# A change to a kernel

A Trainium2 kernel in Tile. Each change is traced through the code before it is run; then its result is given, and at the end why.

## The inputs

From the reference program:

~~~python
D_MODEL = 1024
BATCH = 1
SEQ = 256
DEPTH = 1
N_MEM = 256
NORM_EPS = 1e-6
NEG_INF = -1e30
MIX_WIDTH = D_MODEL
MOBA_WIDTH = MIX_WIDTH // 2
RET_WIDTH = MIX_WIDTH - MOBA_WIDTH
MOBA_HEAD_DIM = 64
MOBA_HEADS = MOBA_WIDTH // MOBA_HEAD_DIM
MOBA_BLOCK = 256
MOBA_TOPK = 3
MOBA_Q_BLOCK = 32
ROPE_THETA = 500000.0
ROPE_DIM = MOBA_HEAD_DIM // 4
RET_HEADS = 4
RET_V_DIM = RET_WIDTH // RET_HEADS
RET_QK_DIM = RET_V_DIM // 2
RET_CHUNK = 128
RET_THETA = 10000.0
CROSS_HEADS = 4
CROSS_HEAD_DIM = D_MODEL // CROSS_HEADS
D_FF = -(-8 * D_MODEL // (3 * 256)) * 256
W_MQ = MOBA_WIDTH
W_MK = MOBA_WIDTH
W_MV = MOBA_WIDTH
W_RQ = RET_HEADS * RET_QK_DIM
W_RK = RET_HEADS * RET_QK_DIM
W_RV = RET_WIDTH
W_RG = RET_WIDTH
IN_PROJ_WIDTH = W_MQ + W_MK + W_MV + W_RQ + W_RK + W_RV + W_RG
kernel_name = "hymba_moba_retnet_sandwich_layer"
_drawn_inputs = setup_inputs
def setup_inputs(seed: int = 0) -> dict:
    key = jax.random.key(seed)
    ks = jax.random.split(key, 16)
    def w(k, shape, fan_in):
        return jax.random.normal(k, shape, jnp.float32) * (fan_in ** -0.5)
    def gain(k):
        return 1.0 + 0.05 * jax.random.normal(k, (DEPTH, D_MODEL), jnp.float32)
    return {
        "x": jax.random.normal(ks[0], (BATCH, SEQ, D_MODEL), jnp.float32),
        "mem": jax.random.normal(ks[1], (BATCH, N_MEM, D_MODEL), jnp.float32),
        "g_pre_mix": gain(ks[2]),
        "w_in": w(ks[3], (DEPTH, D_MODEL, IN_PROJ_WIDTH), D_MODEL),
        "w_out": w(ks[4], (DEPTH, MIX_WIDTH, D_MODEL), MIX_WIDTH),
        "g_post_mix": gain(ks[5]),
        "g_pre_cross": gain(ks[6]),
        "g_mem": gain(ks[7]),
        "w_cq": w(ks[8], (DEPTH, D_MODEL, D_MODEL), D_MODEL),
        "w_ckv": w(ks[9], (DEPTH, D_MODEL, 2 * D_MODEL), D_MODEL),
        "w_co": w(ks[10], (DEPTH, D_MODEL, D_MODEL), D_MODEL),
        "g_post_cross": gain(ks[11]),
        "g_pre_ffn": gain(ks[12]),
        "w_gate_up": w(ks[13], (DEPTH, D_MODEL, 2 * D_FF), D_MODEL),
        "w_down": w(ks[14], (DEPTH, D_FF, D_MODEL), D_FF),
        "g_post_ffn": gain(ks[15]),
    }
def setup_inputs(seed=0):
    import zlib
    import numpy as np
    out = dict(_drawn_inputs(seed))
    spreads = {}
    factors = {}
    for name, (base, spread) in spreads.items():
        noise = np.random.default_rng([zlib.crc32(name.encode()), seed]).standard_normal(out[name].shape)
        drawn = base * np.exp(spread * noise) if base else spread * noise
        out[name] = __import__('jax').numpy.asarray(drawn.astype(out[name].dtype))
    for name, factor in factors.items():
        out[name] = (out[name] * factor).astype(out[name].dtype)
    return out
~~~

## The kernel

This version passes the check below. Parts that the changes do not touch are left out, as marked.

~~~python
from contextlib import ExitStack
import concourse.bass as bass
import concourse.tile as tile
from concourse import mybir
from concourse._compat import with_exitstack
F32 = mybir.dt.float32
F32R = mybir.dt.float32r
BF16 = mybir.dt.bfloat16
AF = mybir.ActivationFunctionType
ALU = mybir.AluOpType
AX = mybir.AxisListType
P = 128
D = 1024
EPS = 1e-6
MOBA_HEADS = 8
RET_HEADS = 4
CROSS_HEADS = 4
RING = 9
RAW = 6
FFN_Q = 64
HOMES = {1: ('kT', 'ret', 'qv', '21'), 2: ('qv', 'kT', 'ret', '21'), 3: ('qv', 'kT', 'ret', '21'), 4: ('kT', 'qv', 'ret', '12')}
SEVEN = tuple(HOMES)
ON_CHIP = (3, 4, 2, 1)
HOME_LOADS = "late-pool"
USE = 'r20 r21 d0 1:1 d1 1:2 1:5 d2 1:6 1:3 d3 1:7 d20 1:4 2:1 d21 2:2 d4 2:5 2:6 2:3 2:7 d5 2:4 3:1 3:2 d7 d9 d6 d8 3:5 3:6 3:3 3:7 d10 3:4 d11 d12 d13 d14 4:1 4:5 4:2 4:6 4:3 4:7 d15 4:4'.split()
SPLIT = 'r20 r21 d0 1:1 1:2 d1 1:5 d2 1:3 1:6 d3 1:7 1:4 d20 2:1 2:2 d4 d21 2:5 2:3 2:6 2:4 2:7 d5 3:2 3:1 d7 d6 d9 d8 3:5 3:3 3:6 3:4 3:7 d10 d12 d11 d14 d13 4:1 4:2 4:5 4:6 4:3 d15 4:7 4:4'.split()
DOWN_END = (16, 17, 18, 19)
FIRST_OUT = (0, 512, 768, 1024)
LAST_OUT = (0, 768, 1024)
ROW_TILES = tuple(int(what[1:]) for what in USE if what[0] == "r")
ROWS_AT = FFN_Q + 8
SEVEN_AT = ROWS_AT + 2 * len(ROW_TILES)
DOWN_AT = SEVEN_AT + 8 * len(SEVEN)
WAIT = {
    "cpb0": 2, "cpb1": 1, "cpv0": 7, "cpv1": 1, "cu0": 3, "cu1": 4, "ex_c0": 2, "ex_c1": 1, "ex_m00": 0,
    "ex_m10": 0, "ex_m11": 5, "f0_0": 8, "f0_1": 5, "g_add": 1, "g_silu": 5, "gate0": 3, "gate1": 6,
    "gp1": 5, "gp2": 0, "k_add": 0, "k_hl": 3, "lag": 2, "ret": 9, "low": 6, "mq": 0, "mb": 0, "mrow": 4, "ms": 21, "mst": 5,
    "nm_c0": 6, "nm_c1": 7, "nm_m00": 5, "nm_m10": 5, "nm_m11": 5, "pace": 58, "pv1": 2, "q_hl": 1, "ro0": 7,
    "ro1": 8, "rope_k0": 4, "rope_k1": 10, "rope_q0": 5, "rope_q1": 8, "rope_r0": 4, "rope_r1": 9, "rs": 0,
    "sc_c0": 0, "sc_c1": 0, "u0": 4, "u1": 3, "u2": 2, "u_add": 4, "u_mul": 4, "u_hl": 4, "xa_cross0": 0, "xa_cross1": 1,
    "xa_mix0": 8, "xa_mix1": 4, "near": 18, "now": 5, "sum": 3, "ts": 2, "ts0": 1, "ts1": 3, "s_silu": 4, "s_t0": 4, "s_mul": 1, "s_t1": 1, "xd": 4, "xh_cross0": 1, "xh_cross1": 1, "xh_mix0": 2, "xh_mix1": 2, "xn0": 2, "xn1": 2, "hold0": 1, "hold": 2, "hold_low": 3,
    "xs": 11, "fg0": 4, "fg1": 0, "xw_cross0": 4, "xw_cross1": 3, "xw_mix0": 4, "xw_mix1": 0,
}
WARM = 9
EARLY = 4
C_ID, C_MASK, C_MCOS, C_MSIN, C_RCOS, C_RSIN, C_DEC, C_END = 0, 128, 384, 416, 448, 576, 704, 1728
@with_exitstack
def tile_hybrid_layer(
    ctx: ExitStack,
    tc: tile.TileContext,
    gx: bass.AP,
    memT: bass.AP,
    x: bass.AP,
    mem: bass.AP,
    gpost: bass.AP,
    consts: bass.AP,
    weights: bass.AP,
    out: bass.AP,
):
    nc = tc.nc
    ctx.enter_context(tc.manual_schedule())
    cpool = ctx.enter_context(tc.tile_pool(name="cpool", bufs=1))
    hlp = ctx.enter_context(tc.tile_pool(name="hlp", bufs=RING))
    rawp = ctx.enter_context(tc.tile_pool(name="rawp", bufs=RAW))
    stp = ctx.enter_context(tc.tile_pool(name="stp", bufs=1))
    t2k = ctx.enter_context(tc.tile_pool(name="t2k", bufs=7))
    p4 = ctx.enter_context(tc.tile_pool(name="p4", bufs=2))
    pt4 = ctx.enter_context(tc.tile_pool(name="pt4", bufs=3))
    actp = ctx.enter_context(tc.tile_pool(name="actp", bufs=1))
    sm = ctx.enter_context(tc.tile_pool(name="sm", bufs=12))
    psS = ctx.enter_context(tc.tile_pool(name="psS", bufs=1, space=bass.MemoryType.PSUM))
    psB = ctx.enter_context(tc.tile_pool(name="psB", bufs=3, space=bass.MemoryType.PSUM))
    psC = ctx.enter_context(tc.tile_pool(name="psC", bufs=1, space=bass.MemoryType.PSUM))
    def tok(t):
        return slice(t * P, (t + 1) * P)
    def tmp2k(name):
        return t2k.tile([P, 512], F32, tag="t2k", name=name)
    def small(name):
        return sm.tile([P, 8], F32, tag="sm", name=name)
    turn = [0]
    def accS(name, slot=None):
        if slot is None:
            slot = turn[0]
            turn[0] = (slot + 1) % 4
        return psS.tile([P, 512], F32, tag=f"S{slot}", name=name)
    def accB(name):
        return psB.tile([P, 512], F32, tag="B", name=name)
    def accC(name):
        return psC.tile([P, 4, P], F32, tag="C", name=name)
    cst = cpool.tile([P, C_DEC], F32, tag="cst", name="cst")
    xg = cpool.tile([P, 288], F32, tag="xg", name="xg")
    gp = xg[:, 0:32].rearrange("p (g k) -> p g k", g=4)
    x_sb = cpool.tile([P, 2, D], F32, tag="x", name="x_sb")
    junk = cpool.tile([P, D], BF16, tag="junk", name="junk")
    mhalf = cpool.tile([P, 8], F32, tag="mhalf", name="mhalf")
    ident = cst[:, C_ID:C_ID + P]
    mcos = cst[:, C_MCOS:C_MCOS + 32].rearrange("p (t d) -> p t d", t=2)
    msin = cst[:, C_MSIN:C_MSIN + 32].rearrange("p (t d) -> p t d", t=2)
    rcos = cst[:, C_RCOS:C_RCOS + 128].rearrange("p (t d) -> p t d", t=2)
    rsin = cst[:, C_RSIN:C_RSIN + 128].rearrange("p (t d) -> p t d", t=2)
    T = {}
    rstd = {}
    emitted = set()
    def need(*keys):
        missing = [k for k in keys if k not in emitted]
        assert not missing, missing
    def st_tile(name, tag):
        T[f"{name}_k"] = stp.tile([P, 8, 512], F32R, tag=tag, name=name)
        T[name] = T[f"{name}_k"].rearrange("p k (s m) -> p s k m", s=2)
    raws, hls = {}, {}
    items = [("w", q) for q in range(FFN_Q)]
    queue = []
    sums = {}
    def load_home(engine, g, home, part, w):
        if part == 0:
            sums[(g, home)] = actp.tile([P, 2, D], F32, tag=home, name=f"sum_{home}{g}")
        engine.dma_start(sums[(g, home)][:, part, :], weights[w])
    def load_weight():
        if not queue:
            return
        q = queue.pop(0)
        kind, w = items[q][:2]
        if kind == "w":
            raws[q] = rawp.tile([P, D], F32, tag="raw", name=f"raw{q}")
            nc.sync.dma_start(raws[q], weights[w])
        else:
            for key in firsts[q]:
                if key[:2] not in follows:
                    load_home(nc.sync, *key)
            load_weight()
    homes = {}
    ringed = []
    split_at = {}
    ret_kept = [1000, 1000]
    beside = {}
    firsts, follows, released = {}, {}, {}
    def free_home(q, i):
        if len(ringed) < RING or last_use[ringed[-RING]] + WAIT["lag"] <= i:
            return "hl"
        if q >= FFN_Q and ("oT", 7, 1) in emitted:
            for tag in ("qv", "kT", "ret") if q < FFN_Q + 8 else ("ret",) if not ret_kept[0] - WAIT["ret"] < q <= ret_kept[1] else ():
                if tag not in homes or last_use[homes[tag]] + WAIT["lag"] <= i:
                    return tag
        return None
    def split_weight(q, parts=1, home="hl"):
        kind = items[q][0]
        if kind == "w":
            raw = raws.pop(q)
        else:
            g, tag, part = items[q][2:5]
            raw = sums[(g, tag)][:, part, :]
        if home == "hl":
            ringed.append(q)
            h = hlp.tile([P, 2, D], F32R, tag="hl", name=f"hl{q}")
        else:
            homes[home] = q
            h = actp.tile([P, 2, D], F32R, tag=home, name=f"hl{q}")
        w = D // parts
        for i in range(parts):
            n = slice(i * w, (i + 1) * w)
            nc.scalar.activation(h[:, 0, n], raw[:, n], AF.Copy)
            nc.vector.tensor_tensor(out=h[:, 1, n], in0=raw[:, n], in1=h[:, 0, n].bitcast(F32), op=ALU.subtract)
        hls[q] = h
        split_at[q] = step_no[0]
        if kind != "w":
            plus, more = items[q][5:7]
            if plus is not None:
                nc.vector.tensor_tensor(out=raw, in0=raw, in1=sums[(g, plus)][:, part, :], op=ALU.add)
            if more is not None:
                nc.gpsimd.dma_start(raw, weights[more], accum_op=ALU.add)
            for key in released.get(q, ()):
                load_home(nc.gpsimd if HOME_LOADS == "late-pool" else nc.sync, *key)
        if kind == "w":
            load_weight()
    def inv_rms(key, ss0, ss1=None, n=1):
        v = small(f"v_{key}")
        if ss1 is None:
            nc.vector.tensor_scalar(v[:, :n], ss0, EPS, None, op0=ALU.add)
        else:
            nc.vector.tensor_scalar(v[:, :n], ss0, ss1, EPS, op0=ALU.add, op1=ALU.add)
        r = cpool.tile([P, 8], F32, tag=f"r_{key}", name=f"r_{key}")
        nc.gpsimd.tensor_tensor(out=r[:, :n], in0=v[:, :n], in1=mhalf[:, :n], op=ALU.pow)
        rstd[key] = r
        return r
    def mean_square(dst, src, n):
        nc.scalar.activation(junk[:, :n], src, AF.Square, scale=1.0 / 32.0, accum_out=dst)
    def gain_split(name, g, src, k):
        dst, cols = T[name], slice(0, 256)
        emitted.update(((name, k, 0), (name, k, 1)))
        nc.scalar.activation(dst[:, 0, k, cols], src, AF.Copy, scale=gp[:, g, k:k + 1])
        nc.vector.scalar_tensor_tensor(dst[:, 1, k, cols], src, gp[:, g, k:k + 1], dst[:, 0, k, cols].bitcast(F32),
                                       op0=ALU.mult, op1=ALU.subtract)
    def split4(name, k0, t, c, n=4):
        dst = T[name][:, 0] if name == "fT" else T[name]
        nc.scalar.activation(dst[:, 0, k0:k0 + n, tok(t)], c[:, :n, :], AF.Copy)
        nc.vector.tensor_tensor(out=dst[:, 1, k0:k0 + n, tok(t)], in0=c[:, :n, :],
                                in1=dst[:, 0, k0:k0 + n, tok(t)].bitcast(F32), op=ALU.subtract)
        emitted.update((name, k, t) for k in range(k0, k0 + n))
    def evac(dst, acc, r):
        nc.scalar.activation(dst, acc, AF.Copy, scale=r)
    def row_rms(key):
        T[f"R_{key}"] = cpool.tile([P, 256], F32, tag="R", name=f"R_{key}")
        c = accC(f"c_R_{key}")
        for t in range(2):
            nc.tensor.transpose(c[:, t, :], rstd[f"{key}{t}"][:, 0:1].to_broadcast([P, P]), ident)
        nc.scalar.activation(T[f"R_{key}"], c[:, 0:2, :].rearrange("p t k -> p (t k)"), AF.Copy)
    active = []
    step_no = [0]
    resumed = [0]
    def spawn(gen, wait=0):
        active.append([step_no[0] + wait, gen])
    def run_side():
        for item in list(active):
            while item[0] <= step_no[0]:
                resumed[0] += 1
                try:
                    item[0] = step_no[0] + next(item[1])
                except StopIteration:
                    active.remove(item)
                    break
    def moba_qk(kind, t, acc):
        nat = tmp2k(f"nat_{kind}{t}")
        evac(nat, acc, rstd[f"x{t}"][:, 0:1])
# ... lines 224 to 240 left out
    def softmax_unit(key, n, keys, scale, fill, row=None, finish=None, after=None):
# ... lines 242 to 248 left out
        p = p4.tile([P, D], F32, tag="p4", name=f"p_{key}")
# ... lines 250 to 269 left out
        if finish is None:
            pt = pt4.tile([P, 8, P], F32, tag="pt4", name=f"ptT_{key}")
# ... lines 272 to 283 left out
    def masked_banks(t, g):
        keys = P * (t + 1)
        mask = cst[:, C_MASK + 256 - keys:C_MASK + 256]
        T[f"s_m{t}{g}"] = [accS(f"s_m{t}{g}{e}", e) for e in range(2)]
        wide = mask[:, None, :].to_broadcast([P, 512 // keys, keys])
        one, two = [s.rearrange("p (h k) -> p h k", k=keys) for s in T[f"s_m{t}{g}"]]
        nc.scalar.activation(one, wide, AF.Copy)
        nc.vector.tensor_copy(two, wide)
        yield 0
    def moba_unit(t, g, after=None):
# ... lines 294 to 310 left out
    def moba_units():
        yield from moba_unit(0, 0, masked_banks(1, 0))
        yield WAIT["u1"]
        yield from moba_unit(1, 0, masked_banks(1, 1))
        yield WAIT["u2"]
        yield from moba_unit(1, 1)
# ... lines 317 to 389 left out
        on = tmp2k(f"on{t}")
# ... lines 391 to 395 left out
    def ret_gate(t, acc):
        sg = tmp2k(f"rsg{t}")
        nc.scalar.activation(sg, acc, AF.Silu, scale=rstd[f"x{t}"][:, 0:1])
        on = T[f"ron{t}"]
        nc.vector.tensor_tensor(out=on, in0=on, in1=sg, op=ALU.mult)
        yield WAIT[f"gate{t}"]
        c = accC(f"c_ro{t}")
        for j in range(4):
            nc.tensor.transpose(c[:, j, :], on[:, j * P:(j + 1) * P], ident)
        split4("mixT", 4, t, c)
    posts = {}
    def load_gpost(i, wait=0):
        if wait:
            yield wait
        g = cpool.tile([P, D], F32, tag="gpost", name=f"gpost{i}")
        nc.sync.dma_start(g, gpost[i:i + 1, :].to_broadcast([P, D]))
        T["gpost"] = g
        yield 0
    def post_half(stage, t, half, acc):
        key = f"{stage}{t}"
        if key not in posts:
            posts[key] = (small(f"ss_{key}"), [None, None])
        ss, cg = posts[key]
        mean_square(ss[:, half:half + 1], acc, 512)
        cg[half] = tmp2k(f"cg_{key}{half}")
        nc.vector.tensor_tensor(out=cg[half], in0=acc, in1=T["gpost"][:, half * 512:(half + 1) * 512], op=ALU.mult)
    def post_add(stage, t):
        ss, cg = posts.pop(f"{stage}{t}")
        r = inv_rms(f"p_{stage}{t}", ss[:, 0:1], ss[:, 1:2])
        for half in range(2):
            xs = x_sb[:, t, half * 512:(half + 1) * 512]
            nc.vector.scalar_tensor_tensor(xs, cg[half], r[:, 0:1], xs, op0=ALU.mult, op1=ALU.add)
    def post_and_pre(stage, t, g, dst_name, key):
# ... lines 429 to 434 left out
        dst = T[dst_name]
        src = x_sb[:, t, :]
        if stage == "cross":
            src = p4.tile([P, D], F32, tag="p4", name=f"xn{t}")
# ... lines 439 to 455 left out
        if stage == "cross" and t == 1 and SEVEN:
            spawn(token_sums(), WAIT["ts"])
    def tri(dst, a, b, start, stop):
        nc.tensor.matmul(dst, a[0], b[0], start=start, stop=False, skip_group_check=True)
        nc.tensor.matmul(dst, a[0], b[1], start=False, stop=False, skip_group_check=True)
        nc.tensor.matmul(dst, a[1], b[0], start=False, stop=stop, skip_group_check=True)
    def hi_lo(hi, lo, src):
        nc.scalar.activation(hi, src, AF.Copy)
        nc.vector.tensor_tensor(out=lo, in0=src, in1=hi.bitcast(F32), op=ALU.subtract)
    def half_tiles(name):
        return [pt4.tile([P, 4, 256], F32R, tag="pt4", name=f"{name}{i}") for i in range(2)]
    def cross_unit(t):
        def fill(s):
            qh, ql, kh, kl = T["cqh"], T["cql"], T["ckh"], T["ckl"]
            for h in range(4):
                for kk in range(2):
                    k = 2 * h + kk
                    tri(s[h // 2][:, (h % 2) * 256:(h % 2 + 1) * 256],
                        (qh[:, k, tok(t)], ql[k // 4][:, k % 4, tok(t)]), (kh[:, k, :], kl[:, k, :]), kk == 0, kk == 1)
                if h == 1:
                    yield WAIT[f"sc_c{t}"]
            emitted.add(f"cs{t}")
        def finish(b, src):
            if "pth" not in T:
                need("cs0", "cs1")
                T["pth"] = actp.tile([P, 8, 256], F32R, tag="ret", name="pth")
                T["ptl"] = half_tiles("ptl")
            hi_lo(T["pth"][:, 4 * b:4 * b + 4, tok(t)], T["ptl"][b][:, :, tok(t)], src)
            emitted.add(f"pc{t}{b}")
        return softmax_unit(f"c{t}", 4, 256, 0.0625, fill, rstd[f"x1{t}"], finish)
    def cross_pv(hp):
        need(f"pc0{hp}", f"pc1{hp}")
        for pair in range(2):
            a = accS(f"co{hp}{pair}").rearrange("p (j q) -> p j q", j=2)
            k0 = 4 * hp + 2 * pair
            h = k0 // 2
            for i in range(2):
                n = slice((k0 + i) * P, (k0 + i + 1) * P)
                for mb in range(2):
                    tri(a[:, i, :], (T["cvh"][:, mb, n], T["cvl"][:, mb, n]),
                        (T["pth"][:, 2 * h + mb, :], T["ptl"][hp][:, 2 * pair + mb, :]), mb == 0, mb == 1)
            hi_lo(T["oT"][:, 0, k0:k0 + 2, :], T["oT"][:, 1, k0:k0 + 2, :], a)
            emitted.update(("oT", k0 + i, t) for i in range(2) for t in range(2))
            if pair == 0:
                yield WAIT[f"cpb{hp}"]
    def ffn_up(t, acc):
        f = tmp2k(f"f0_{t}")
        nc.vector.tensor_tensor(out=f, in0=acc, in1=T[f"sg0_{t}"], op=ALU.mult)
        yield WAIT[f"f0_{t}"]
        c = accC(f"c_f0_{t}")
        for i in range(4):
            nc.tensor.transpose(c[:, i, :], f[:, i * P:(i + 1) * P], ident)
        split4("fT", 0, t, c)
    def ffn_gate(t, acc):
        sg = tmp2k(f"sg0_{t}")
        nc.scalar.activation(sg, acc, AF.Silu)
        T[f"sg0_{t}"] = sg
        yield 0
    def ffn_gate_T(i, acc):
        buf = tmp2k(f"sg{i}")
        T[f"sg{i}"] = buf
        sg = buf[:, 0:256]
        nc.scalar.activation(sg, acc[:, 256:512], AF.Copy)
        yield WAIT["g_add"]
        nc.vector.tensor_tensor(out=sg, in0=acc[:, 0:256], in1=sg, op=ALU.add)
        yield WAIT["g_silu"]
        nc.scalar.activation(sg, sg, AF.Silu)
        emitted.add(f"sg{i}")
    def ffn_up_T(i, acc):
        buf = T.pop(f"sg{i}")
        f = buf[:, 256:512]
        nc.scalar.activation(f, acc[:, 256:512], AF.Copy)
        yield WAIT["u_add"]
        nc.vector.tensor_tensor(out=f, in0=acc[:, 0:256], in1=f, op=ALU.add)
        yield WAIT["u_mul"]
        need(f"sg{i}")
        nc.vector.tensor_tensor(out=f, in0=f, in1=buf[:, 0:256], op=ALU.mult)
        yield WAIT["u_hl"]
        if i == 20:
            T["f5"] = p4.tile([P, 2, 2, 256], F32R, tag="p4", name="f5")
        dst = T["f5"] if i >= 20 else T["fT"][:, (i // 4) % 2]
        hi_lo(dst[:, 0, i % 4, :], dst[:, 1, i % 4, :], f)
        emitted.update(("fT", i, t) for t in range(2))
        if i < 20:
            emitted.difference_update(("fT", i - 8, t) for t in range(2))
    def token_sums():
        T["comb"] = [(pt4 if i < 3 else p4).tile([P, 2, 4, P], F32R, tag="pt4" if i < 3 else "p4", name=f"comb{i}")
# ... lines 543 to 548 left out
            nc.vector.tensor_tensor(out=pair, in0=T["x2T"][:, 0, ks, :].bitcast(F32), in1=T["x2T"][:, 1, ks, :].bitcast(F32),
                                    op=ALU.add)
# ... lines 551 to 560 left out
    def token_operand(m, i):
        plain_k = {1: (2 * i, 0), 2: (2 * i + 1, 0), 4: (2 * i + 1, 1)}
        if m in plain_k:
            k, t = plain_k[m]
            return T["x2T"][:, 0, k, tok(t)], T["x2T"][:, 1, k, tok(t)]
        need(f"comb{i}")
        c = {7: 0, 5: 1, 6: 2, 3: 3}[m]
        return T["comb"][i][:, 0, c, :], T["comb"][i][:, 1, c, :]
    def f_store(g, t, f):
        c = accC(f"c_f{g}_{t}")
        for i in range(4):
            nc.tensor.transpose(c[:, i, :], f[:, i * P:(i + 1) * P], ident)
        dst = T["fT"][:, g % 2]
        nc.scalar.activation(dst[:, 0, :, tok(t)], c, AF.Copy)
        nc.vector.tensor_tensor(out=dst[:, 1, :, tok(t)], in0=c, in1=dst[:, 0, :, tok(t)].bitcast(F32), op=ALU.subtract)
        emitted.update(("fT", 4 * g + i, t) for i in range(4))
        emitted.difference_update(("fT", 4 * g - 8 + i, t) for i in range(4))
# ... lines 578 to 605 left out
    def final(t, n):
        nc.sync.dma_start(out[tok(t), n], x_sb[:, t, n])
# ... lines 608 to 630 left out
    def out_done(c, t, acc):
        post_half("mix", t, c, acc)
        if c == 1:
            spawn(post_and_pre("mix", t, 1, "x1T", "x1"))
            if t == 1:
                spawn(load_gpost(1, WAIT["gp1"]))
    def k_done(i, acc):
        kf = tmp2k(f"kf{i}")[:, 0:256]
        nc.scalar.activation(kf, acc[:, 256:512], AF.Copy)
        yield WAIT["k_add"]
        nc.vector.tensor_tensor(out=kf, in0=acc[:, 0:256], in1=kf, op=ALU.add)
        nc.vector.tensor_tensor(out=kf, in0=kf, in1=T["R_mem"], op=ALU.mult)
        yield WAIT["k_hl"]
        hi_lo(T["ckh"][:, i, :], T["ckl"][:, i, :], kf)
    def cq_done(i, acc):
        qf = tmp2k(f"qf{i}")[:, 0:256]
        nc.scalar.activation(qf, acc[:, 256:512], AF.Copy)
        yield WAIT["k_add"]
        nc.vector.tensor_tensor(out=qf, in0=acc[:, 0:256], in1=qf, op=ALU.add)
        yield WAIT["k_hl"] if i < 7 else WAIT["q_hl"]
        hi_lo(T["cqh"][:, i, :], T["cql"][i // 4][:, i % 4, :], qf)
        emitted.add(f"cq{i}")
        if i == 7:
            need(*[f"cq{k}" for k in range(8)])
            for t in range(2):
                spawn(cross_unit(t), WAIT[f"cu{t}"])
    def v_done(c, t, acc):
        if "cvh" not in T:
            need("cs0", "cs1")
            T["cvh"] = actp.tile([P, 2, D], F32R, tag="kT", name="cvh")
            T["cvl"] = actp.tile([P, 2, D], F32R, tag="qv", name="cvl")
        n = slice(c * 512, (c + 1) * 512)
        r = rstd[f"mem{t}"][:, 0:1]
        evac(T["cvh"][:, t, n], acc, r)
        nc.vector.scalar_tensor_tensor(T["cvl"][:, t, n], acc, r, T["cvh"][:, t, n].bitcast(F32), op0=ALU.mult,
                                       op1=ALU.subtract)
        if t == 1:
            spawn(cross_pv(c), WAIT[f"cpv{c}"])
    def co_done(c, t, acc):
        post_half("cross", t, c, acc)
        if c == 1:
            spawn(post_and_pre("cross", t, 3, "x2T", "x2"))
            if t == 1:
                spawn(load_gpost(2, WAIT["gp2"]))
# ... lines 675 to 689 left out
    def last_done(a, b, src):
        if not ends:
            T["cg"] = p4.tile([P, D], F32, tag="p4", name="cg_ffn1")
# ... lines 693 to 708 left out
    nq = [0]
    def col_steps(order, tiles, done, st, skip=0):
        count, seen = {}, {}
        for c, _ in order:
            count[c] = count.get(c, 0) + 1
        base = nq[0]
        nq[0] += len(order)
        seqs = [(i, t) for ts in tiles for i in range(len(order)) for t in ts]
        for i, t in seqs:
            c, kp = order[i]
            s = seen.get((c, t), 0)
            seen[(c, t)] = s + 1
            if i < skip:
                continue
            steps.append(("col", base + i, t, st, kp, (c, t), s == 0, s + 1 == count[c], done))
    def row_steps(tiles, done, st):
        for i in tiles:
            for half in range(2):
                steps.append(("row", nq[0], half, st, i, done))
            nq[0] += 1
    def plain(chunks):
        return [(c, kp) for c in chunks for kp in range(4)]
    both = [(0, 1)]
    first_then = [(0,), (1,)]
    starts = {}
    def mark(name):
        starts[name] = len(steps)
    mark("in")
    early = [(c, kp) for kp in range(4) for c in (0, 1)]
    for q in range(EARLY):
        for c in range(2):
            steps.append(("first", q, c))
            if q == 0 and c == 0:
                steps.append(("none", 0))
    col_steps(early, both, in_done, "xT", EARLY)
    for c in range(2, 6):
        col_steps(plain([c]), both, in_done, "xT")
    mark("out")
    for c in range(2):
        col_steps([(c, kp) for kp in (2, 3, 0, 1)], both, out_done, "mixT")
    mark("k")
    row_steps(range(8), k_done, "memT")
    mark("cq")
    row_steps(range(8), cq_done, "x1T")
    mark("v")
    col_steps(plain([0, 1]), both, v_done, "memT")
    mark("co")
    col_steps([(0, 0), (0, 1), (1, 0), (1, 1), (0, 2), (0, 3), (1, 2), (1, 3)], first_then, co_done, "oT")
    mark("ffn")
    def gu_first(c, t, acc):
        if c == 0:
            spawn(ffn_gate(t, acc), WAIT[f"fg{t}"])
        else:
            spawn(ffn_up(t, acc))
    def gu_done(i, acc):
        return ffn_up_T(i - 100, acc) if i >= 100 else ffn_gate_T(i, acc)
    col_steps(plain([0, 1]), first_then, gu_first, "x2T")
    items += [("w", q) for q in range(FFN_Q, FFN_Q + 8)]
    def add(q_item):
        items.append(q_item)
        return len(items) - 1
    def seven_items(g, w0):
        b = {"11": w0, "12": w0 + 2, "21": w0 + 4, "22": w0 + 6}
        one, two, three = HOMES[g][:3]
        held = HOMES[g][3] if three else None
        here = g in ON_CHIP
        plus = {1: three if held == "12" else None, 5: two if here else None, 6: three if held == "21" else None,
                3: three if held == "12" else None}
        more = {1: "12", 5: "22", 6: "21", 3: "12"}
        chain = {m: (kind, w, home, plus.get(m), None if plus.get(m) else more.get(m))
                 for m, kind, w, home in ((1, "first", "11", one), (3, "first", "22", two), (5, "sum", None, one),
                                          (6, "sum", None, one), (7, "sum", None, two), (4, "sum", None, one))}
        if held == "21":
            chain[2] = ("first", "21", three, None, None)
# ... lines 783 to 786 left out
        for m, (kind, source, home, plus, more) in chain.items():
# ... lines 788 to 791 left out
    def seven_step(g, m, part, q):
        acc = {1: "X", 6: "X", 7: "X", 4: "X", 2: "Z", 5: "Y", 3: "Y"}[m]
        begin = part == 0 and m in (1, 2, 5)
        steps.append(("seven", q, g, m, part, acc, begin))
# ... lines 796 to 805 left out
    for what in USE:
        if what[0] == "r":
            for up in range(2):
                for half in range(2):
                    steps.append(("row", place[what][up], half, "x2T", int(what[1:]) + 100 * up, gu_done))
        elif what[0] == "d":
            k = int(what[1:])
            for t in range(2):
                steps.append(("down", place[what], t, k // 4, k % 4, (0, 1)))
        else:
            for part in range(2):
                seven_step(int(what[0]), int(what[2]), part, place[what][part])
    blocks = [(place[f"d{k}"], k) for k in DOWN_END]
    for q, k in blocks:
        steps.append(("down", q, 0, k // 4, k % 4, (0, 1)))
    for half, piece in ((1, (0, 256)), (0, (0, 512)), (1, (256, 512))):
        for q, k in blocks:
            steps.append(("down", q, 1, k // 4, k % 4, (half,), piece))
    NQ = len(items)
    kept = [q for q, item in enumerate(items) if item[0] != "w" and "ret" in (item[3], item[5])]
    if kept:
        ret_kept[:] = kept[0], kept[-1]
    loads, last_read = {}, {}
    for q, item in enumerate(items):
        if item[0] == "w":
            continue
        kind, w, g, home, part, plus = item[:6]
        if kind == "first":
            firsts[q] = [(g, home, part, w)]
            if (g, home, part) in beside:
                firsts[q].append((g, beside[(g, home, part)][0], part, beside[(g, home, part)][1]))
            for key in firsts[q]:
                loads.setdefault(key[:2], []).append(key)
        for h in (home, plus):
            if h:
                last_read[(g, h)] = q
    if HOME_LOADS != "early":
        for home in ("kT", "qv", "ret"):
            users = [key for key in loads if key[1] == home]
            for a, b in zip(users, users[1:]):
                follows[b] = a
                released.setdefault(last_read[a], []).extend(sorted(loads[b], key=lambda k: k[2]))
    last_use, first_use = {}, {}
    for i, s in enumerate(steps):
        last_use[s[1]] = i
        first_use.setdefault(s[1], i)
    due = {NQ: len(steps)}
    for q in reversed(range(NQ)):
        due[q] = min(first_use[q], due[q + 1] - 1)
    after = {}
    for q, item in enumerate(items):
        if item[0] == "sum":
            after[q] = max(p for p in range(q) if items[p][0] != "w" and items[p][2:5] == item[2:5])
    nc.gpsimd.memset(mhalf, -0.5)
    raws[0] = rawp.tile([P, D], F32, tag="raw", name="raw0")
    nc.scalar.dma_start(raws[0][:, 0:512], weights[0, :, 0:512])
    xr = [p4.tile([P, 4, 256], F32, tag="p4", name=f"xr{i}") for i in range(2)]
    nc.scalar.dma_start(xr[0][:, 1, :], gx[:, 288:544])
    nc.scalar.preload_act_table(AF.Exp)
    warm = accC("warm").rearrange("p j k -> p (j k)")
    def one(n):
        return nc.const_aps.tensor(1.0, [P, n], BF16)
    for _ in range(WARM):
        nc.tensor.matmul(warm, one(P), one(512), start=True, stop=True)
    qv = actp.tile([P, 2048], F32, tag="qv", name="qv")
    T["qT"] = qv[:, 0:1024].rearrange("p (j m) -> p j m", j=4)
    T["mv"] = qv[:, 1024:2048].rearrange("p (t d) -> p t d", t=2)
    kr = actp.tile([P, 2048], F32, tag="kT", name="kr")
    T["kT"] = kr[:, 0:1024].rearrange("p (j m) -> p j m", j=4)
    T["rqT"] = kr[:, 1024:1536].rearrange("p (j m) -> p j m", j=2)
    T["rkT"] = kr[:, 1536:2048].rearrange("p (j m) -> p j m", j=2)
    rvd = actp.tile([P, 2048], F32, tag="ret", name="rvd")
    T["rv"] = rvd[:, 0:1024].rearrange("p (t d) -> p t d", t=2)
    T["decay"] = rvd[:, 1024:2048].rearrange("p (h i) -> p h i", h=RET_HEADS)
    st_tile("xT", "stA")
    st_tile("mixT", "stB")
    raws[1] = rawp.tile([P, D], F32, tag="raw", name="raw1")
    nc.sync.dma_start(xg, gx[:, 0:288])
    nc.sync.dma_start(raws[0][:, 512:1024], weights[0, :, 512:1024])
    nc.sync.dma_start(raws[1][:, 0:512], weights[1, :, 0:512])
    nc.sync.dma_start(raws[1][:, 512:1024], weights[1, :, 512:1024])
    nc.sync.dma_start(xr[0][:, 2:4, :], gx[:, 544:1056].rearrange("p (k m) -> p k m", k=2))
    queue[:] = [q for q in range(2, len(items)) if items[q][0] in ("w", "first")]
    load_weight()
    load_weight()
    nc.sync.dma_start(xr[1], gx[:, 1056:2080].rearrange("p (k m) -> p k m", k=4))
    load_weight()
    def x_split(*ks):
        for k in ks:
            gain_split("xT", 0, xr[k // 4][:, k % 4, :], k)
    def mem_stats():
        mn = []
        for t in range(2):
            m = pt4.tile([P, D], F32, tag="pt4", name=f"memn{t}")
            nc.sync.dma_start(m, mem[tok(t), :])
            mn.append(m)
        nc.sync.dma_start(rvd[:, 1024:2048], consts[:, C_DEC:])
        spawn(load_gpost(0))
        yield WAIT["mst"]
        for t in range(2):
            ss = small(f"ss_mem{t}")
            mean_square(ss[:, 0:1], mn[t], D)
            inv_rms(f"mem{t}", ss[:, 0:1])
        yield WAIT["mrow"]
        row_rms("mem")
    def x_load():
        for t in range(2):
            nc.sync.dma_start(x_sb[:, t, :], x[tok(t), :])
        nc.sync.dma_start(cst[:, :C_DEC], consts[:, :C_DEC])
        yield 0
    def x_stats():
        for t in range(2):
            ss = small(f"ss_x{t}")
            mean_square(ss[:, 0:1], x_sb[:, t, :], D)
            inv_rms(f"x{t}", ss[:, 0:1])
        yield 0
    def mem_split():
        mr = [p4.tile([P, 4, 256], F32, tag="p4", name=f"mr{i}") for i in range(2)]
        for i in range(2):
            nc.sync.dma_start(mr[i], memT[:, 4 * i:4 * i + 4, :])
        yield 4
        st_tile("memT", "stA")
        for k in range(8):
            gain_split("memT", 2, mr[k // 4][:, k % 4, :], k)
            yield 1
    raw = raws.pop(0)
    hls[0] = hlp.tile([P, 2, D], F32R, tag="hl", name="hl0")
    ringed.append(0)
# ... lines 934 to 948 left out
    accs, downs = {}, {}
    for i, s in enumerate(steps):
# ... lines 951 to 953 left out
        if i == starts["k"]:
            st_tile("x1T", "stB")
            T["ckh"] = actp.tile([P, 8, 256], F32R, tag="kT", name="ckh")
            T["ckl"] = actp.tile([P, 8, 256], F32R, tag="qv", name="ckl")
        if i == starts["cq"]:
            T["cqh"] = actp.tile([P, 8, 256], F32R, tag="ret", name="cqh")
# ... lines 960 to 963 left out
            st_tile("x2T", "stA")
        if i == starts["ffn"]:
            f = stp.tile([P, 2, 2, 4, 256], F32R, tag="stB", name="fT")
# ... lines 967 to 976 left out
                    nc.tensor.matmul(accs[(c, t)], T["xT"][:, hx, q, tok(t)], h[:, hw, :], start=begin, stop=False)
        elif s[0] == "col":
            _, q, t, st, kp, key, first, last, done = s
            if first:
                accs[key] = accC(f"acc{i}").rearrange("p j k -> p (j k)") if st == "memT" and key == (1, 0) else accB(f"acc{i}")
            acc = accs[key]
            h = hls[q].rearrange("p s (k n) -> p s k n", k=2)
            for kk in range(2):
                k = 2 * kp + kk
                need((st, k, t))
                xh = T[st][:, 0, k, tok(t)]
                xl = T[st][:, 1, k, tok(t)]
                nc.tensor.matmul(acc, xh, h[:, 0, kk, :], start=(first and kk == 0), stop=False)
                nc.tensor.matmul(acc, xh, h[:, 1, kk, :], start=False, stop=False)
                nc.tensor.matmul(acc, xl, h[:, 0, kk, :], start=False, stop=(last and kk == 1))
            if last:
                del accs[key]
                done(key[0], t, acc)
        elif s[0] == "row":
            _, q, half, st, nt, done = s
            if half == 0:
                accs["row"] = accB(f"acc{i}")
            acc = accs["row"]
            if half == 0:
                need(*[(st, k, t) for k in range(8) for t in range(2)])
            wide, narrow = (range(6), ()) if half == 0 else (range(6, 8), range(8))
            if q % 2:
                wide, narrow = (range(2), range(8)) if half == 0 else (range(2, 8), ())
            ops = [(k, 1) for k in wide] + [(k, 0) for k in narrow]
            if q % 2 and half == 0:
                ops = ops[2:] + ops[:2]
            for k, w in ops:
                begin = half == 0 and (k, w) == ops[0]
                end = half == 1 and (k, w) == ops[-1]
                if w:
                    nc.tensor.matmul(acc, hls[q][:, 0, k * P:(k + 1) * P], T[f"{st}_k"][:, k, :], start=begin, stop=end,
                                     skip_group_check=True)
                else:
                    nc.tensor.matmul(acc[:, 0:256], hls[q][:, 1, k * P:(k + 1) * P], T[st][:, 0, k, :], start=begin,
                                     stop=end, skip_group_check=True)
            if half == 1:
# ... lines 1018 to 1041 left out
        elif s[0] == "seven":
# ... lines 1043 to 1047 left out
            for kk in range(2):
                xh, xl = token_operand(m, 2 * part + kk)
                end = part == 1 and kk == 1
                for n, (a, w) in enumerate(((xh, 0), (xh, 1), (xl, 0))):
                    nc.tensor.matmul(acc, a, h[:, w, kk, :], start=begin and kk == 0 and n == 0, stop=end and n == 2,
                                     skip_group_check=True)
            if part == 1:
                spawn(seven_done(g, m, accs[(g, name)]))
        if i in opening:
            opening[i]()
        if i in late:
            spawn(late[i]())
        run_side()
        quiet = resumed[0] == 0
        resumed[0] = 0
        if pending_split:
            q = pending_split[0]
            paced = q <= 2 + WAIT["pace"] * 0.01 * i
            home = free_home(q, i)
            hold = 0 <= i - starts["ffn"] + WAIT["hold0"] < WAIT["hold"] and q - s[1] > WAIT["hold_low"]
            if q >= FFN_Q + 8:
                paced = q not in after or split_at[after[q]] + WAIT["sum"] <= i
                near = due[q] - i <= (WAIT["near"] if i - split_at[q - 1] >= 2 else WAIT["now"])
            else:
                near = q - s[1] <= WAIT["low"]
            if paced and home and not hold and (quiet or near):
                split_weight(pending_split.pop(0), 2 if q < 4 else 1, home)
    step_no[0] += 1000
    run_side()
    assert not active and not pending_split
def _layout(inputs):
    import numpy as np
    a = {k: np.asarray(v) for k, v in inputs.items()}
    def cols(w, c0, order, n=512):
        return [w[kp * 256:(kp + 1) * 256, c0:c0 + n].reshape(2, P, n).transpose(1, 0, 2).reshape(P, 2 * n)
                for kp in order]
    k4 = range(4)
    blocks = []
    w_in, w_out = a["w_in"][0], a["w_out"][0]
    blocks += [w_in[k * P:(k + 1) * P, 0:D] for k in k4]
# ... lines 1088 to 1094 left out
    def rows(w, i):
        return [w[:, i * P:(i + 1) * P].reshape(8, P, P).transpose(1, 0, 2).reshape(P, D)]
    w_cq, w_ckv, w_co = a["w_cq"][0], a["w_ckv"][0], a["w_co"][0]
    for w in (w_ckv, w_cq):
        for i in range(8):
            blocks += rows(w, i)
    for c in (2, 3):
        blocks += cols(w_ckv, c * 512, k4)
    for half in range(2):
        for c in range(2):
            blocks += cols(w_co, c * 512, (2 * half, 2 * half + 1))
    gu, dn = a["w_gate_up"][0], a["w_down"][0]
    ff = dn.shape[0]
    def gate_up(tiles):
        return [b for i in tiles for b in rows(gu, i) + rows(gu, ff // P + i)]
    def quarter(k_half, c0):
        ks = [2 * i + k_half for i in range(4)]
        return [np.concatenate([gu[k * P:(k + 1) * P, c0:c0 + 512] for k in ks[2 * b:2 * b + 2]], axis=1) for b in range(2)]
    def seven(j):
        return [b for k_half in range(2) for c0 in (512 * j, ff + 512 * j) for b in quarter(k_half, c0)]
    blocks += cols(gu, 0, k4) + cols(gu, ff, k4) + gate_up(ROW_TILES)
    for j in SEVEN:
        blocks += seven(j)
    blocks += [dn[k * P:(k + 1) * P] for k in range(ff // P)]
    weights = np.stack(blocks)
    def tiles_T(v):
        return np.ascontiguousarray(v[0].T.reshape(8, P, 256).transpose(1, 0, 2))
# ... lines 1122 to 1145 left out
    return {
        "gx": np.concatenate([gpre.reshape(P, 32), tiles_T(a["x"]).reshape(P, 2048)], axis=1),
        "memT": tiles_T(a["mem"]),
        "x": np.ascontiguousarray(a["x"][0]),
        "mem": np.ascontiguousarray(a["mem"][0]),
        "gpost": gpost,
        "consts": c,
        "weights": weights,
    }
def kernel(**inputs):
    import concourse.bacc as _bacc
    import concourse.tile as _tile
    from concourse import mybir as _mybir
    from concourse.bass_utils import run_bass_kernel_spmd as _run
    nc = _bacc.Bacc("TRN2", target_bir_lowering=False, num_devices=1)
    arrays, args = {}, []
    for name, v in _layout(inputs).items():
        arrays[f"in_{name}_dram"] = v
        args.append(nc.dram_tensor(f"in_{name}_dram", v.shape, _mybir.dt.from_np(v.dtype), kind="ExternalInput").ap())
    args.append(nc.dram_tensor("out_0_dram", (256, D), _mybir.dt.float32, kind="ExternalOutput").ap())
    with _tile.TileContext(nc) as tc:
# ... lines 1167 to 1170 left out
~~~

## The check

Each version is built for the chip and then run in the instruction-level simulator with its race detector on. The run must end, and the outputs must be finite and agree with the reference within bounds. A version can fail by a data race, a semaphore race, a deadlock, NaN or inf, wrong values, a read of memory that it has not written, or a refusal by the build. The simulator fills memory that was never written with NaN and refuses most reads of bytes that still belong to an earlier tile. Tile gives a tile its slot at its first write; tiles of one tag take their slots in the order in which the code first writes them, while other ready work may be reordered; a deadlock over slots is found when the kernel is built.

## Change 1, to the kernel above

~~~diff
--- before.py
+++ after.py
@@ -18,17 +18,19 @@
 RING = 9
 RAW = 6
 FFN_Q = 64
-HOMES = {1: ('kT', 'ret', 'qv', '21'), 2: ('qv', 'kT', 'ret', '21'), 3: ('qv', 'kT', 'ret', '21'), 4: ('kT', 'qv', 'ret', '12')}
+HOMES = {0: ('hA', 'hB', 'ret', '21'), 1: ('kT', 'qv', None, None), 2: ('hA', 'hB', 'ret', '21'),
+         3: ('kT', 'qv', None, None), 4: ('hA', 'hB', 'ret', '12')}
 SEVEN = tuple(HOMES)
-ON_CHIP = (3, 4, 2, 1)
+ON_CHIP = (3, 4, 2, 1, 0)
+DMA_LOW = ()
 HOME_LOADS = "late-pool"
-USE = 'r20 r21 d0 1:1 d1 1:2 1:5 d2 1:6 1:3 d3 1:7 d20 1:4 2:1 d21 2:2 d4 2:5 2:6 2:3 2:7 d5 2:4 3:1 3:2 d7 d9 d6 d8 3:5 3:6 3:3 3:7 d10 3:4 d11 d12 d13 d14 4:1 4:5 4:2 4:6 4:3 4:7 d15 4:4'.split()
-SPLIT = 'r20 r21 d0 1:1 1:2 d1 1:5 d2 1:3 1:6 d3 1:7 1:4 d20 2:1 2:2 d4 d21 2:5 2:3 2:6 2:4 2:7 d5 3:2 3:1 d7 d6 d9 d8 3:5 3:3 3:6 3:4 3:7 d10 d12 d11 d14 d13 4:1 4:2 4:5 4:6 4:3 d15 4:7 4:4'.split()
+USE = '0:1 0:2 1:1 1:2 r20 r21 0:5 0:6 0:3 0:7 0:4 1:5 d20 1:6 1:3 d21 1:7 d0 1:4 d1 2:1 d2 2:2 2:5 d3 2:6 2:3 d4 2:7 2:4 d5 3:1 d6 3:2 d7 3:5 d8 3:6 3:3 d9 3:7 d10 3:4 d11 4:1 d12 4:5 d13 4:2 4:6 d14 4:3 4:7 d15 4:4'.split()
+SPLIT = '0:1 0:2 1:1 1:2 r20 0:5 r21 0:3 0:6 0:7 0:4 1:5 d20 1:3 1:6 d21 1:7 d0 1:4 d1 2:1 2:2 d2 2:5 2:3 d3 2:6 d4 2:7 d5 2:4 3:1 d6 3:2 d7 3:5 d8 3:3 3:6 d9 3:7 d10 3:4 d11 4:1 d12 4:2 4:5 d13 4:3 4:6 d14 4:7 d15 4:4'.split()
 DOWN_END = (16, 17, 18, 19)
 FIRST_OUT = (0, 512, 768, 1024)
 LAST_OUT = (0, 768, 1024)
 ROW_TILES = tuple(int(what[1:]) for what in USE if what[0] == "r")
-ROWS_AT = FFN_Q + 8
+ROWS_AT = FFN_Q
 SEVEN_AT = ROWS_AT + 2 * len(ROW_TILES)
 DOWN_AT = SEVEN_AT + 8 * len(SEVEN)
 WAIT = {
@@ -38,7 +40,7 @@
     "nm_c0": 6, "nm_c1": 7, "nm_m00": 5, "nm_m10": 5, "nm_m11": 5, "pace": 58, "pv1": 2, "q_hl": 1, "ro0": 7,
     "ro1": 8, "rope_k0": 4, "rope_k1": 10, "rope_q0": 5, "rope_q1": 8, "rope_r0": 4, "rope_r1": 9, "rs": 0,
     "sc_c0": 0, "sc_c1": 0, "u0": 4, "u1": 3, "u2": 2, "u_add": 4, "u_mul": 4, "u_hl": 4, "xa_cross0": 0, "xa_cross1": 1,
-    "xa_mix0": 8, "xa_mix1": 4, "near": 18, "now": 5, "sum": 3, "ts": 2, "ts0": 1, "ts1": 3, "s_silu": 4, "s_t0": 4, "s_mul": 1, "s_t1": 1, "xd": 4, "xh_cross0": 1, "xh_cross1": 1, "xh_mix0": 2, "xh_mix1": 2, "xn0": 2, "xn1": 2, "hold0": 1, "hold": 2, "hold_low": 3,
+    "xa_mix0": 8, "xa_mix1": 4, "near": 18, "now": 5, "sum": 3, "ts": 0, "ts0": 1, "ts1": 0, "s_silu": 4, "s_t0": 4, "s_mul": 1, "s_t1": 1, "xd": 4, "xh_cross0": 1, "xh_cross1": 1, "xh_mix0": 2, "xh_mix1": 2, "xn0": 2, "xn1": 2, "hold0": 1, "hold": 2, "hold_low": 3,
     "xs": 11, "fg0": 4, "fg1": 0, "xw_cross0": 4, "xw_cross1": 3, "xw_mix0": 4, "xw_mix1": 0,
 }
 WARM = 9
@@ -88,8 +90,9 @@
     def accC(name):
         return psC.tile([P, 4, P], F32, tag="C", name=name)
     cst = cpool.tile([P, C_DEC], F32, tag="cst", name="cst")
-    xg = cpool.tile([P, 288], F32, tag="xg", name="xg")
-    gp = xg[:, 0:32].rearrange("p (g k) -> p g k", g=4)
+    gains = cpool.tile([P, 32], F32, tag="gains", name="gains")
+    xg = t2k.tile([P, 512], F32, tag="t2k", name="xg")
+    gp = gains.rearrange("p (g k) -> p g k", g=4)
     x_sb = cpool.tile([P, 2, D], F32, tag="x", name="x_sb")
     junk = cpool.tile([P, D], BF16, tag="junk", name="junk")
     mhalf = cpool.tile([P, 8], F32, tag="mhalf", name="mhalf")
@@ -131,19 +134,21 @@
     homes = {}
     ringed = []
     split_at = {}
-    ret_kept = [1000, 1000]
+    keep = {}
     beside = {}
     firsts, follows, released = {}, {}, {}
     def free_home(q, i):
         if len(ringed) < RING or last_use[ringed[-RING]] + WAIT["lag"] <= i:
             return "hl"
         if q >= FFN_Q and ("oT", 7, 1) in emitted:
-            for tag in ("qv", "kT", "ret") if q < FFN_Q + 8 else ("ret",) if not ret_kept[0] - WAIT["ret"] < q <= ret_kept[1] else ():
-                if tag not in homes or last_use[homes[tag]] + WAIT["lag"] <= i:
+            for tag in ("qv", "kT", "ret", "hA", "hB"):
+                if not keep[tag][0] - WAIT["ret"] < q <= keep[tag][1] and (tag not in homes or
+                                                                           last_use[homes[tag]] + WAIT["lag"] <= i):
                     return tag
         return None
     def split_weight(q, parts=1, home="hl"):
         kind = items[q][0]
+        dma_low = kind == "w" and items[q][1] - DOWN_AT in DMA_LOW
         if kind == "w":
             raw = raws.pop(q)
         else:
@@ -159,7 +164,11 @@
         for i in range(parts):
             n = slice(i * w, (i + 1) * w)
             nc.scalar.activation(h[:, 0, n], raw[:, n], AF.Copy)
-            nc.vector.tensor_tensor(out=h[:, 1, n], in0=raw[:, n], in1=h[:, 0, n].bitcast(F32), op=ALU.subtract)
+            if dma_low:
+                nc.scalar.activation(h[:, 1, n], h[:, 0, n].bitcast(F32), AF.Copy, scale=-1.0)
+                nc.gpsimd.dma_start(h[:, 1, n], weights[items[q][1]], accum_op=ALU.add)
+            else:
+                nc.vector.tensor_tensor(out=h[:, 1, n], in0=raw[:, n], in1=h[:, 0, n].bitcast(F32), op=ALU.subtract)
         hls[q] = h
         split_at[q] = step_no[0]
         if kind != "w":
@@ -186,10 +195,11 @@
         nc.scalar.activation(junk[:, :n], src, AF.Square, scale=1.0 / 32.0, accum_out=dst)
     def gain_split(name, g, src, k):
         dst, cols = T[name], slice(0, 256)
+        gain = (xg if name == "xT" else gains)[:, 8 * g + k:8 * g + k + 1]
         emitted.update(((name, k, 0), (name, k, 1)))
-        nc.scalar.activation(dst[:, 0, k, cols], src, AF.Copy, scale=gp[:, g, k:k + 1])
-        nc.vector.scalar_tensor_tensor(dst[:, 1, k, cols], src, gp[:, g, k:k + 1], dst[:, 0, k, cols].bitcast(F32),
-                                       op0=ALU.mult, op1=ALU.subtract)
+        nc.scalar.activation(dst[:, 0, k, cols], src, AF.Copy, scale=gain)
+        nc.vector.scalar_tensor_tensor(dst[:, 1, k, cols], src, gain, dst[:, 0, k, cols].bitcast(F32), op0=ALU.mult,
+                                       op1=ALU.subtract)
     def split4(name, k0, t, c, n=4):
         dst = T[name][:, 0] if name == "fT" else T[name]
         nc.scalar.activation(dst[:, 0, k0:k0 + n, tok(t)], c[:, :n, :], AF.Copy)
@@ -498,19 +508,6 @@
             emitted.update(("oT", k0 + i, t) for i in range(2) for t in range(2))
             if pair == 0:
                 yield WAIT[f"cpb{hp}"]
-    def ffn_up(t, acc):
-        f = tmp2k(f"f0_{t}")
-        nc.vector.tensor_tensor(out=f, in0=acc, in1=T[f"sg0_{t}"], op=ALU.mult)
-        yield WAIT[f"f0_{t}"]
-        c = accC(f"c_f0_{t}")
-        for i in range(4):
-            nc.tensor.transpose(c[:, i, :], f[:, i * P:(i + 1) * P], ident)
-        split4("fT", 0, t, c)
-    def ffn_gate(t, acc):
-        sg = tmp2k(f"sg0_{t}")
-        nc.scalar.activation(sg, acc, AF.Silu)
-        T[f"sg0_{t}"] = sg
-        yield 0
     def ffn_gate_T(i, acc):
         buf = tmp2k(f"sg{i}")
         T[f"sg{i}"] = buf
@@ -755,15 +752,8 @@
     mark("co")
     col_steps([(0, 0), (0, 1), (1, 0), (1, 1), (0, 2), (0, 3), (1, 2), (1, 3)], first_then, co_done, "oT")
     mark("ffn")
-    def gu_first(c, t, acc):
-        if c == 0:
-            spawn(ffn_gate(t, acc), WAIT[f"fg{t}"])
-        else:
-            spawn(ffn_up(t, acc))
     def gu_done(i, acc):
         return ffn_up_T(i - 100, acc) if i >= 100 else ffn_gate_T(i, acc)
-    col_steps(plain([0, 1]), first_then, gu_first, "x2T")
-    items += [("w", q) for q in range(FFN_Q, FFN_Q + 8)]
     def add(q_item):
         items.append(q_item)
         return len(items) - 1
@@ -822,9 +812,9 @@
         for q, k in blocks:
             steps.append(("down", q, 1, k // 4, k % 4, (half,), piece))
     NQ = len(items)
-    kept = [q for q, item in enumerate(items) if item[0] != "w" and "ret" in (item[3], item[5])]
-    if kept:
-        ret_kept[:] = kept[0], kept[-1]
+    for tag in ("qv", "kT", "ret", "hA", "hB"):
+        kept = [q for q, item in enumerate(items) if item[0] != "w" and tag in (item[3], item[5])]
+        keep[tag] = (kept[0], kept[-1]) if kept else (1000, 1000)
     loads, last_read = {}, {}
     for q, item in enumerate(items):
         if item[0] == "w":
@@ -840,7 +830,7 @@
             if h:
                 last_read[(g, h)] = q
     if HOME_LOADS != "early":
-        for home in ("kT", "qv", "ret"):
+        for home in ("kT", "qv", "ret", "hA", "hB"):
             users = [key for key in loads if key[1] == home]
             for a, b in zip(users, users[1:]):
                 follows[b] = a
@@ -880,7 +870,7 @@
     st_tile("xT", "stA")
     st_tile("mixT", "stB")
     raws[1] = rawp.tile([P, D], F32, tag="raw", name="raw1")
-    nc.sync.dma_start(xg, gx[:, 0:288])
+    nc.sync.dma_start(xg[:, 0:288], gx[:, 0:288])
     nc.sync.dma_start(raws[0][:, 512:1024], weights[0, :, 512:1024])
     nc.sync.dma_start(raws[1][:, 0:512], weights[1, :, 0:512])
     nc.sync.dma_start(raws[1][:, 512:1024], weights[1, :, 512:1024])
@@ -914,6 +904,7 @@
         nc.sync.dma_start(cst[:, :C_DEC], consts[:, :C_DEC])
         yield 0
     def x_stats():
+        nc.vector.tensor_copy(gains, xg[:, 0:32])
         for t in range(2):
             ss = small(f"ss_x{t}")
             mean_square(ss[:, 0:1], x_sb[:, t, :], D)
@@ -1065,7 +1056,7 @@
             paced = q <= 2 + WAIT["pace"] * 0.01 * i
             home = free_home(q, i)
             hold = 0 <= i - starts["ffn"] + WAIT["hold0"] < WAIT["hold"] and q - s[1] > WAIT["hold_low"]
-            if q >= FFN_Q + 8:
+            if q >= FFN_Q:
                 paced = q not in after or split_at[after[q]] + WAIT["sum"] <= i
                 near = due[q] - i <= (WAIT["near"] if i - split_at[q - 1] >= 2 else WAIT["now"])
             else:
@@ -1112,7 +1103,7 @@
         return [np.concatenate([gu[k * P:(k + 1) * P, c0:c0 + 512] for k in ks[2 * b:2 * b + 2]], axis=1) for b in range(2)]
     def seven(j):
         return [b for k_half in range(2) for c0 in (512 * j, ff + 512 * j) for b in quarter(k_half, c0)]
-    blocks += cols(gu, 0, k4) + cols(gu, ff, k4) + gate_up(ROW_TILES)
+    blocks += gate_up(ROW_TILES)
     for j in SEVEN:
         blocks += seven(j)
     blocks += [dn[k * P:(k + 1) * P] for k in range(ff // P)]
@@ -1157,7 +1148,7 @@
     import concourse.tile as _tile
     from concourse import mybir as _mybir
     from concourse.bass_utils import run_bass_kernel_spmd as _run
-    nc = _bacc.Bacc("TRN2", target_bir_lowering=False, num_devices=1)
+    nc = _bacc.Bacc("TRN2", target_bir_lowering=False, num_devices=1, dynamic_dma_scratch_size=2048)
     arrays, args = {}, []
     for name, v in _layout(inputs).items():
         arrays[f"in_{name}_dram"] = v
~~~

### Trace

1. Hunks in order.
- `HOMES` gains group 0. Groups 0, 2 and 4 use the new tags `hA`, `hB` and `ret`; groups 1 and 3 use `kT`, `qv`.
- `DMA_LOW = ()`, new `USE`/`SPLIT`, `ROWS_AT = FFN_Q`.
- `ts` and `ts1` become 0.
- `xg` moves to tag `t2k`; a new `gains` tile is in `cpool`.
- `keep` replaces `ret_kept`; `free_home` offers five tags and excludes kept ranges.
- `split_weight` has a `dma_low` arm.
- `gain_split` reads `xg` or `gains`.
- `ffn_up`, `ffn_gate`, `gu_first` and items 64..71 are removed.
- `keep` and `follows` are computed over five tags.
- The `xg` load is sliced, and `x_stats` copies the gains.
- The near/paced test starts at `FFN_Q`; `_layout` drops the eight column blocks; the DMA scratch is 2048.

2. Coverage. D_FF = 2816, so there are 22 tiles. `SEVEN` 0..4 covers tiles 0..19 and the rows cover 20 and 21. `USE` names seven products for each of five groups, plus d0..d15, d20 and d21; `DOWN_END` gives 16..19. `SPLIT` holds the same set. `_layout` now has `gate_up(ROW_TILES)` at index 64, then `seven`, then down, which matches `ROWS_AT`, `SEVEN_AT = 68` and `DOWN_AT = 108`. Values and indices agree.

3. Does `dma_low` act? `items[q][1] - DOWN_AT in DMA_LOW` tests an empty tuple, so that arm is never taken.

4. Gains. `xg[:, 0:288]` is loaded before the xT splits, which read columns 8*0+k. `gains` is written by `tensor_copy(gains, xg[:, 0:32])` in `x_stats`. Its printed reader is `gain_split("memT", 2, ...)`, and `gp` is a view of it. The order of `x_stats` and `mem_split` is in left-out lines. An [P,32] SBUF copy is legal for VectorE, and the `xg` slot frees after it.

5. Space in bytes per partition.
- `cpool` before: 2816 + 1152 + 8192 + 2048 + 32 + 1024 + 4096 + 512 = 19872.
- `hl` 73728, `raw` 24576, `stA`/`stB` 32768, `t2k` 14336, `p4` 8192, `pt4` 12288, `actp` 24576, `sm` 384.
- The total is 210720, against about 208 KiB usable (224 KiB less 16 KiB of scratch; SBUF page of the Trainium skill).
- The change adds 16384 + 128 − 1152 = 15360 and gives back 14336 of scratch: 226080 against about 227,200. It fits by about 1,100.

6. fT buffers. Group 2 is stored into half 0 after `2:3` and `2:4`, and d0..d3 stand before that. Group 3 is stored after d4..d7, group 4 after d8..d11. f5 is written at r20/r21 and read at d20 and d21, later. This closes.

7. PSUM accumulators for overlapping groups. `0:1 0:2 1:1 1:2` opens X and Z of two groups. By `begin = ... m in (1, 2, 5)`, Z holds product 2 only and is free after its reader. The peak of long-lived tiles is 0X, 1X and 0Y. The allocating lines are left out, so nothing is claimed here.

8. Readiness of x2T. The last co step is i = 128 and ffn starts at 129. Four products of two parts take steps 129..136, all with t = 0 operands. r20 at 137 needs every (k, t). The old code first asked for t = 1 at 137 too, though only for k 0 and 1. `post_and_pre` is partly left out; the cross1 waits 1 + 1 + 3 + 2 fit before 137. No failure is shown.

9. Home loads: when does the first load into `ret` enter the program? The queue holds items of kind "w" or "first". Formerly items 64..71 were "w", then rows and d0 came before any "first". Now items 64, 65 are 0:1 and 66, 67 are 0:2. Since `held == "21"`, `chain[2] = ("first", "21", three, ...)` gives 0:2 the home `ret`. `load_weight` on a "first" loads it and calls itself until it meets a "w", so one call emits 64 through 67. (0, `ret`) is the first user of its tag, hence not in `follows`, and `nc.sync` loads it immediately.

10. Which split triggers that call? raws 0 and 1 plus three `load_weight()` calls reach item 4. Each later split loads one more. The load that may follow item 0's split is in left-out lines, so item 64 is popped by the split of q = 59 (or 60 without that load).

11. Step numbers. The "in" part is 8 + 1 + 8 + 32 = 49 steps, out ends at 65, k at 81, cq at 97, v at 113, co at 129. Item 48 is used at 97 and 98, 49 at 99 and 100, 50 at 101 and 102, 51 at 103 and 104. `free_home` for q = 59 needs `last_use[50] + 2 = 104 <= i`. Pace needs i ≥ 99. `near` (q − s[1] ≤ 6) forces it at s[1] = 53, i = 107; a quiet step may take it at 104 or 105. For q = 60 the ring opens at 106, and 107 is a likely quiet step.

12. When is `pth`, also tag `ret`, first written? `cq_done(7)` starts at 96 and resumes at 97 (`q_hl` 1). `cross_unit(0)` starts at 100 (`cu0` 3). `softmax_unit` is partly left out; its waits are `sc_c0` 0, `nm_c0` 6, `ex_c0` 2, so `finish` is at about 108. `cross_pv(0)` at 104 + 7 = 111 needs `pc00` and `pc10`, which agrees. `T["pth"]` is thus first written at about 108, after the `sum_ret0` DMA at 104..107.

13. Does `kT` suffer too? `cvh` is first written at i = 103, before 104, so `sum_kT1` follows it. Only `ret` is inverted.

14. Consequence. Tag `ret` has one slot (`actp` bufs=1), with order rvd, cqh, sum_ret0, pth. `pth` must wait for the release of `sum_ret0`, which needs the split of 0:2 and its later sums. Those splits sit behind pth's `hi_lo` in ScalarE's code order, which `tc.manual_schedule()` fixes. The hi_lo waits for the slot and the release waits for the hi_lo. That is a cycle.

15. `keep` does not help: it only restrains `free_home`, not `load_home`. `follows` orders users among group homes only, not against `pth`.

16. Weighing. Space, layout, gains and fT close. The step-14 cycle rests on waits in partly hidden lines with a margin of one to four steps, yet every estimate puts the load first. The forecast is a deadlock over the `ret` slot, found when the kernel is built. Should it instead pass, the riskiest access is that same `sum_ret0` load, and an earlier `pth` write would close it.

Verdict before the run: it deadlocks (chance of passing: 35 in 100).

### Result

The version deadlocked.

~~~text
DeadlockException: Deadlock detected!
Tile pth_1863 (needed by I-1866, InstActivation from kernel.py::473) is waiting for a slot of tag 'ret' of pool 'actp' (bufs=1); all of that tag's slots are held by sum_ret0_1826.
Tile sum_kT1_1829 (needed by I-1830, InstDMACopy from kernel.py::120) is waiting for a slot of tag 'kT' of pool 'actp' (bufs=1); all of that tag's slots are held by cvh_1791.
If the tiles on a line above must be live at the same time, raise bufs= for their tag or give some of them another tag.
  line 1157, in kernel: with _tile.TileContext(nc) as tc:
~~~

## Why change 1 failed

Another version passed the same check. Against the failing version:

~~~diff
--- before.py
+++ after.py
@@ -18,10 +18,10 @@
 RING = 9
 RAW = 6
 FFN_Q = 64
-HOMES = {0: ('hA', 'hB', 'ret', '21'), 1: ('kT', 'qv', None, None), 2: ('hA', 'hB', 'ret', '21'),
-         3: ('kT', 'qv', None, None), 4: ('hA', 'hB', 'ret', '12')}
+HOMES = {0: ('hA', 'kT', None, None), 1: ('hB', 'qv', None, None), 2: ('hA', 'kT', 'ret', '21'),
+         3: ('hB', 'qv', None, None), 4: ('hA', 'kT', 'ret', '12')}
 SEVEN = tuple(HOMES)
-ON_CHIP = (3, 4, 2, 1, 0)
+ON_CHIP = (4, 3, 2, 1)
 DMA_LOW = ()
 HOME_LOADS = "late-pool"
 USE = '0:1 0:2 1:1 1:2 r20 r21 0:5 0:6 0:3 0:7 0:4 1:5 d20 1:6 1:3 d21 1:7 d0 1:4 d1 2:1 d2 2:2 2:5 d3 2:6 2:3 d4 2:7 2:4 d5 3:1 d6 3:2 d7 3:5 d8 3:6 3:3 d9 3:7 d10 3:4 d11 4:1 d12 4:5 d13 4:2 4:6 d14 4:3 4:7 d15 4:4'.split()
@@ -36,7 +36,7 @@
 WAIT = {
     "cpb0": 2, "cpb1": 1, "cpv0": 7, "cpv1": 1, "cu0": 3, "cu1": 4, "ex_c0": 2, "ex_c1": 1, "ex_m00": 0,
     "ex_m10": 0, "ex_m11": 5, "f0_0": 8, "f0_1": 5, "g_add": 1, "g_silu": 5, "gate0": 3, "gate1": 6,
-    "gp1": 5, "gp2": 0, "k_add": 0, "k_hl": 3, "lag": 2, "ret": 9, "low": 6, "mq": 0, "mb": 0, "mrow": 4, "ms": 21, "mst": 5,
+    "gp1": 5, "gp2": 0, "k_add": 0, "k_hl": 3, "lag": 2, "ret": 20, "low": 6, "mq": 0, "mb": 0, "mrow": 4, "ms": 21, "mst": 5,
     "nm_c0": 6, "nm_c1": 7, "nm_m00": 5, "nm_m10": 5, "nm_m11": 5, "pace": 58, "pv1": 2, "q_hl": 1, "ro0": 7,
     "ro1": 8, "rope_k0": 4, "rope_k1": 10, "rope_q0": 5, "rope_q1": 8, "rope_r0": 4, "rope_r1": 9, "rs": 0,
     "sc_c0": 0, "sc_c1": 0, "u0": 4, "u1": 3, "u2": 2, "u_add": 4, "u_mul": 4, "u_hl": 4, "xa_cross0": 0, "xa_cross1": 1,
@@ -986,7 +986,7 @@
         elif s[0] == "row":
             _, q, half, st, nt, done = s
             if half == 0:
-                accs["row"] = accB(f"acc{i}")
+                accs["row"] = (accS if st == "x2T" else accB)(f"acc{i}")
             acc = accs["row"]
             if half == 0:
                 need(*[(st, k, t) for k in range(8) for t in range(2)])
~~~

`load_weight` writes a "first" item's home at once, on `nc.sync`, if that home is not in `follows`, and calls itself until it meets a "w". The change puts `0:1 0:2 1:1` at items 64 to 69, directly behind the cross weights, and `HOMES[0]` gives `0:2` the home `ret`. The load reached at the split of item 59 or 60, likely steps 104 to 107, therefore writes `sum_ret0` before `finish` writes `T["pth"]`, also tag `ret` with bufs=1. The message shows exactly this: `pth_1863` waits while `sum_ret0_1826` holds the slot. `sum_ret0` is released only after the `0:2` splits, whose ScalarE copies stand behind the pth `hi_lo`. The `kT` line follows from it: `cvh_1791` stays until `cross_pv`, which needs pth, so `sum_kT1_1829` waits too. The check section states the rule: tiles of one tag are first written in the order in which the code writes them, and a tile gets its slot at its first write.

In the kernel before change 1 items 64 to 71, `r20 r21` and `d0` were all "w" before any "first". The repaired `HOMES` gives `0:1` and `1:1` the homes `hA` and `hB`, holds nothing for `0:2`, and among the groups `ret` is first taken by group 2 at `2:2`, long after pth. That removes the inversion, a cure. The other changed lines (`ON_CHIP`, the wait `ret`, and `accS` for the x2T rows) do not decide when `sum_ret0` is loaded.

On a chip. The build stops while the instructions are being ordered, so no program exists and nothing reaches a chip.

The trace in hindsight. The right cause was reached; steps 9 to 14 decided it. Step 9 is false in "so one call emits 64 through 67": items 68 and 69 (`1:1`) are "first" with home `kT`, so the recursion goes on at least past 69, which is how `sum_kT1` arises in the same burst. Step 13's reading that `sum_kT1` follows `cvh` is confirmed by the message. The space sum in step 5 (226080 of about 227,200) and the step numbers recount correctly. The time of pth, about 108, rested on the left-out `softmax_unit`; the message settles that `sum_ret0` came first. Step 7 left the PSUM accumulators open, and this result does not settle them.

To carry over. When reordered work puts a prefetched tile on a single-slot tag nearer the front of the load queue, compare the step at which the prefetch is emitted with the step of the first write of every other tile on that tag. Follow a recursive loader until it really stops.
